# A change to a kernel

A Trainium2 kernel in raw Bass. Each change is traced through the code before it is run; then its result is given, and at the end why.

## The inputs

From the reference program:

~~~python
D_MODEL = 1024
BATCH = 1
SEQ = 512
DEPTH = 1
DEC_BATCH = 8
DEC_SEQ = 4
PAST_LEN = 256
PAGE_SIZE = 128
D_RNN = D_MODEL
RNN_BLOCKS = 16
RNN_BLOCK_W = D_RNN // RNN_BLOCKS
CONV_W = 4
LRU_C = 8.0
N_HEADS = 8
HEAD_DIM = 64
ATT_W = N_HEADS * HEAD_DIM
IDX_HEADS = 8
IDX_DIM = 64
TOPK_MAX = 256
QBLOCK = 128
N_BUCKETS = 32
MAX_DISTANCE = 128
D_FF = ((-(-8 * D_MODEL // 3) + 255) // 256) * 256
P_DIM = 256
EPS = 1e-6
IN_WIDTHS = (D_RNN, D_RNN, ATT_W, ATT_W, ATT_W, IDX_HEADS * IDX_DIM, IDX_DIM, IDX_HEADS, D_MODEL, D_MODEL)
D_IN = sum(IN_WIDTHS)
kernel_name = 'hybrid_rglru_dsa_decoder_step'
~~~

The reference program's inputs, by name, type and shape:

~~~text
x_prompt: float32 [1, 512, 1024]
x_sample: float32 [8, 4, 1024]
p_prompt: float32 [1, 1, 512, 256]
p_sample: float32 [1, 8, 4, 256]
cache_k: float32 [1, 20, 128, 8, 64]
cache_v: float32 [1, 20, 128, 8, 64]
cache_idx_k: float32 [1, 20, 128, 64]
state_rglru_h: float32 [1, 8, 1024]
state_conv: float32 [1, 8, 3, 1024]
page_table: int32 [8, 2]
rel_bias: float32 [32, 8]
norm_mix: float32 [1, 1024]
w_in: float32 [1, 1024, 6216]
conv_w: float32 [1, 4, 1024]
conv_b: float32 [1, 1024]
w_rg_a: float32 [1, 16, 64, 64]
b_rg_a: float32 [1, 1024]
w_rg_x: float32 [1, 16, 64, 64]
b_rg_x: float32 [1, 1024]
lru_lambda: float32 [1, 1024]
w_rnn_out: float32 [1, 1024, 1024]
w_att_out: float32 [1, 512, 1024]
w_o: float32 [1, 1024, 1024]
norm_ffn: float32 [1, 1024]
w_ffn_gate: float32 [1, 1024, 2816]
w_ffn_up: float32 [1, 1024, 2816]
w_ffn_down: float32 [1, 2816, 1024]
norm_ple: float32 [1, 1024]
w_ple_gate: float32 [1, 1024, 1024]
w_ple_proj: float32 [1, 256, 1024]
norm_final: float32 [1024]
~~~

## The kernel

This version passes the check below. Parts that the changes do not touch are left out, as marked.

~~~python
from contextlib import ExitStack
import numpy as np
import concourse.bass as bass
from concourse import mybir
F32 = mybir.dt.float32
F32R = mybir.dt.float32r
I32 = mybir.dt.int32
ALU = mybir.AluOpType
ACT = mybir.ActivationFunctionType
P = 128
D = 1024
DC = D // P
SEQ = 512
NB = 8
NJ = 4
NS = NB * NJ
T = SEQ + NS
HT = T // 2
TT = SEQ // P
NH = 8
HD = 64
ATT = NH * HD
HP = NH // 2
PG = 128
# ... lines 25 to 34 left out
LW = 640
LR = 32
# ... lines 37 to 42 left out
RING = 4
UC = 8
# ... lines 45 to 50 left out
FA = 12
FFN_HALVES = ((0, FA), (FA, FC - FA))
R_MIX, R_FFN, R_PLE, R_FIN, R_CW, R_CB, R_BA, R_BX, R_LAM, R_SC, R_SH = 0, 1, 2, 3, 4, 8, 9, 10, 11, 12, 36
NR = 44
C_CP, C_CS, C_HP, C_HS, NC = 0, 3, 27, 28, 36
W_AT = dict(xr=0, gr=D, q=2 * D, k=2 * D + ATT, v=2 * D + 2 * ATT, iq=2 * D + 3 * ATT,
            ik=2 * D + 4 * ATT, ga=2 * D + 4 * ATT + HD + NH, gb=3 * D + 4 * ATT + HD + NH)
def plan_tiles():
# ... lines 59 to 77 left out
            tiles += [square("gate", f, "w_ffn_gate", "h"), square("up", f, "w_ffn_up", "h")]
# ... lines 79 to 83 left out
    tiles += [square("pg", j, "w_ple_gate", "h") for j in range(DC)]
    return tiles
TILES = plan_tiles()
UNITS = [(t, k, u) for t, (_, _, us) in enumerate(TILES) for k, u in enumerate(us)]
FIRST = {}
for _n, (_t, _k, _u) in enumerate(UNITS):
    FIRST.setdefault(TILES[_t][:2] if TILES[_t][0] != "down" else ("down", TILES[_t][1], UNITS[_n][2][1] >= FA), _n)
FIRST_TILE = {}
for _t, (_k, _j, _u) in enumerate(TILES):
    FIRST_TILE.setdefault(_k, _t)
NTH = {}
for _t, (_k, _j, _u) in enumerate(TILES):
    NTH[(_k, _j, _k == "down" and _u[0][1] >= FA)] = _t
LAST_UNIT = {t: n for n, (t, _, _) in enumerate(UNITS)}
STEPS = NH * TT
PAIRS = STEPS // 2
def head_of(s):
    return 2 * (s // (2 * TT)) + s % 2
def block_of(s):
    return s // 2 % TT
# ... lines 104 to 110 stand in the diff
    for b in range(NB - 1):
        jobs += [("kts", b, 0), ("kts", b, 1)]
    jobs += [("vout", t) for t in range(TT + 1)] + [("kts", NB - 1, 0), ("kts", NB - 1, 1)]
    jobs += [("smask", 0), ("smask", 1)]
    for c in range(DC):
        jobs += [("gate", c, 0, 0), ("gate", c, 0, 1), ("gate", c, 1, 0), ("gate", c, 1, 1)]
        if c == 0:
            jobs += ["spt", "spn"]
    jobs.append("so")
    for s in range(STEPS):
        jobs.append(("qk", s))
        if s == 3:
            jobs += ["st_a", "st_b"]
    jobs += [("p", t) for t in range(TT + 1)]
    jobs += [("ss", 1), ("ss", 2), ("ss", 3)]
    return jobs
AUX = {name: n for n, name in enumerate(plan_aux())}
# ... lines 128 to 135 left out
def hybrid_decoder_step(nc, a, o):
# ... lines 137 to 139 left out
    def place(name, shape, dt=F32, over=None, plus=0):
        size = 4 * int(np.prod(shape[1:]))
        if over is None:
            spot[name] = free[0]
            free[0] += (size + 31) // 32 * 32
        else:
            spot[name] = spot[over] + plus
        assert spot[name] + size <= 229344, (name, spot[name] + size - 229344)
        return nc.alloc_sbuf_tensor_at(name, shape, dt, offset=spot[name])
    wraw = place("wraw", [P, RING, UC, P])
    whi = place("whi", [P, RING, UC, P], F32R)
    wlo = place("wlo", [P, RING, UC, P], F32R)
    h_hi = place("h_hi", [P, DC, T], F32R)
    h_lo = place("h_lo", [P, DC, T], F32R)
    act_hi = place("act_hi", [P, FA, T], F32R)
    act_lo = place("act_lo", [P, FA, T], F32R)
    x = place("x", [P, DC, T])
    qT = place("qT", [P, HP, T])
    kT = place("kT", [P, HP, T])
    vtok = place("vtok", [P, TT, ATT])
    iqT = place("iqT", [P, HP, T])
# ... lines 161 to 165 left out
    ident = place("ident", [P, P])
    ones = place("ones", [P, P])
# ... lines 168 to 171 left out
    stat = place("stat", [P, 64])
    sstat = place("sstat", [P, 8])
    top8 = place("top8", [P, 8])
    pt = place("pt", [1, NB * NPG], I32)
    hmul = [place(f"hmul{i}", [P, T]) for i in range(2)]
# ... lines 177 to 183 stand in the diff
    prm = place("prm", [NR, D], F32, "act_lo", 17408)
# ... lines 185 to 191 stand in the diff
    sel = place("sel", [NS, 2, P], F32, "act_hi", 6400)
    selT = place("selT", [P, 2, NS], F32, "act_hi", 7424)
    hm = place("hm", [P, NB // 2, NH], F32, "act_hi", 7680)
    iwsc = place("iwsc", [P, NB // 2, NH], F32, "act_hi", 7808)
    iktok = place("iktok", [P, TT + 1, HD + NH], F32, "act_hi", 7936)
    vT = place("vT", [P, HP, T], F32, "x", 4 * T * (DC - HP))
    ktok = [place(f"ktok{i}", [P, ATT], F32, "act_lo", 2048 * i) for i in range(2)]
    kpg = [place(f"kpg{i}", [P, NPG, ATT], F32, "act_hi", 17408 + 4096 * i) for i in range(2)]
    kts = [place(f"kts{i}", [P, HP, PAST], F32, "act_lo", at) for i, at in enumerate((17920, 22016, 4096, 8192))]
# ... lines 201 to 203 left out
    qbd = place("qbd", [P, HP, NB, NS], F32, "act_hi", 13312)
    vpg = kpg + [place("vpg2", [P, NPG, ATT], F32, "kts0"), place("vpg3", [P, NPG, ATT], F32, "qbd")]
    own = [place(f"own{i}", [P, ATT], F32, "act_lo", 17920 + 2048 * i) for i in range(2)]
    selT2 = place("selT2", [P, 2, NS], F32, "iqT", 4 * DC * 2 * P)
    bias_s = place("bias_s", [P, SK], F32, "ikw")
    bias_n = place("bias_n", [P, NJ], F32, "ikw", 1152)
    bd = place("bd", [P, DC, 2, P], F32, "iqT")
# ... lines 211 to 230 left out
    sqt = [place(f"sqt{i}", [P, T], F32, "iqT", 2176 * (1 + i)) for i in range(2)]
    spread = place("spread", [P, TT + 1, P], F32, "vtok", 4 * T * (PD // P))
    ytok = place("ytok", [P, TT + 1, D], F32, "act_hi")
    psD = nc.alloc_psum_tensor("psD", [P, 4, 512], F32)
    psX = [nc.alloc_psum_tensor(f"psX{i}", [P, 512], F32)[:] for i in range(2)]
    held = nc.alloc_psum_tensor("held", [P, 2, 512], F32)
    psX += [held[:, 0, :], held[:, 1, :]]
    lines_d = nc.dram_tensor("bias_lines", [NH, LR, LW], F32, kind="Internal").ap()
    x_d = nc.dram_tensor("x_saved", [P, DC * T], F32, kind="Internal").ap()
    ctx = ExitStack()
    with ctx:
        def sem(name):
            return ctx.enter_context(nc.semaphore(name))
        def sems(name, n):
            return [sem(f"{name}{i}") for i in range(n)]
        w_loaded = sems("w_loaded", RING)
        w_hi, w_lo, w_used = sem("w_hi"), sem("w_lo"), sem("w_used")
        tile_read = sems("tile_read", 2)
        aux_done, aux_read = sem("aux_done"), sems("aux_read", 2)
        x_in, prm_in, page_in, idxp_in = sems("x_in", TT + 1), sem("prm_in"), sem("page_in"), sem("idxp_in")
        small_in, bd_in, bias_in = sem("small_in"), sem("bd_in"), sem("bias_in")
        kpg_in, th_in, p_in, x_back = sems("kpg_in", 2), sems("th_in", 2), sem("p_in"), sem("x_back")
# ... lines 253 to 261 stand in the diff
        rs_ok, ss_copied, masked_in = sem("rs_ok"), sem("ss_copied"), sem("masked_in")
        topk_ok, topk_s_ok, mask_ok = sem("topk_ok"), sem("topk_s_ok"), sem("mask_ok")
        qbd_ok, slogit_q, sexp_ok, sp_ok = sem("qbd_ok"), sem("slogit_q"), sem("sexp_ok"), sem("sp_ok")
        spv_q, own_ok, so_hi = sem("spv_q"), sem("own_ok"), sem("so_hi")
        lru_a, lru_v, bd_zero, xe_ok, tap0 = sem("lru_a"), sem("lru_v"), sem("bd_zero"), sem("xe_ok"), sem("tap0")
        xc_ok, q_lru, sqrt_ok, u_ok, hs_ok = sem("xc_ok"), sem("q_lru"), sem("sqrt_ok"), sem("u_ok"), sem("hs_ok")
        decay_ok, h0_ok, st_ok, u_w = sem("decay_ok"), sem("h0_ok"), sem("st_ok"), sem("u_w")
        dec_ok = sem("dec_ok")
        yt_ok, y_hi, y_lo = sem("yt_ok"), sem("y_hi"), sem("y_lo")
        tm_ok, exp_ok, p_ok, tr_done = sem("tm_ok"), sem("exp_ok"), sem("p_ok"), sem("tr_done")
        pT_ok, pv_done, o_hi, o_lo = sem("pT_ok"), sem("pv_done"), sem("o_hi"), sem("o_lo")
        m_t, m_hi, m_lo, p_hi_ok = sem("m_t"), sem("m_hi"), sem("m_lo"), sem("p_hi_ok")
        f_hi, f_lo, xf_ok, fs_v, fs_a = sem("f_hi"), sem("f_lo"), sem("xf_ok"), sem("fs_v"), sem("fs_a")
        y_turned, y_half = sem("y_turned"), sems("y_half", 2)
        def tiles_of(kind):
            return [t for t, (k, _, _) in enumerate(TILES) if k == kind]
        def acc(t):
            s = 2 * (t % 2)
            return psD[:, s:s + 2, 0:HT]
        def two(ap):
            return ap.rearrange("p (a b) -> p a b", a=2)
        def seqs(ap):
            return ap.rearrange("p (b c) -> p b c", c=ST)
        def bank(job):
            return psX[AUX[job] % 2]
# ... lines 287 to 289 left out
        def ffn_iterations(eng, pairs, body):
            body(0)
            with eng.Fori(1, pairs // 2 - 1) as it:
                body(it)
            body(pairs // 2 - 1)
        def chunk(tensor, c):
            return tensor[:, c, :] if isinstance(c, int) else tensor[:, bass.ds(c, 1), :].rearrange("p o t -> p (o t)")
        def got_tile(eng, t, it=0):
            eng.wait_ge(w_used, LAST_UNIT[t] + 1 + 4 * it)
        def got_job(eng, job):
            eng.wait_ge(aux_done, AUX[job] + 1)
        def read_job(ins, job):
            return ins.then_inc(aux_read[AUX[job] % 2], 1)
        def read_tile(ins, t):
            return ins.then_inc(tile_read[t % 2], 1)
        def job_read(eng, job):
            n = AUX[job]
            eng.wait_ge(aux_read[n % 2], n // 2 + 1)
        def tile_is_read(eng, kind, j, last=False, it=0):
            t = NTH[(kind, j, last)]
            eng.wait_ge(tile_read[t % 2], t // 2 + 1 + 2 * it)
        def all_read(eng, kind, n):
            tile_is_read(eng, kind, n - 2)
            tile_is_read(eng, kind, n - 1)
# ... lines 314 to 320 stand in the diff
            elif k == 1:
                tile_is_read(eng, "down", c, True)
            else:
                eng.wait_ge(xn_ok, c + 1)
# ... lines 325 to 330 stand in the diff
            def load(n, it=0):
                _, _, (w, r0, rc, c0, cc, _, _) = UNITS[n]
                if n >= RING:
                    sp.wait_ge(w_lo, n - RING + 1 + 4 * it)
                columns = slice(c0, c0 + cc) if isinstance(it, int) else bass.ds(c0 + 2 * P * it, cc)
                src = a[w][0, P * r0:P * (r0 + rc), columns].rearrange("(c p) n -> p c n", p=P)
                sp.dma_start(wraw[:, n % RING, 0:rc, 0:cc], src).then_inc(w_loaded[n % RING], 16)
            def pages(dst, pool, b, got):
                for g in range(NPG):
# ... lines 340 to 356 stand in the diff
            sp.dma_start(relb[:], a["rel_bias"]).then_inc(small_in, 16)
            sp.wait_ge(page_in, 16)
            for b in range(NB):
                for g in range(NPG):
                    page = sp.value_load(pt[0:1, NPG * b + g:NPG * b + g + 1], min_val=0, max_val=n_pool - 1)
                    src = a["cache_idx_k"][0, bass.ds(page, 1)].rearrange("o s d -> (o s) d")
# ... lines 363 to 370 stand in the diff
            job_read(sp, "lines_a")
            job_read(sp, "lines_b")
            sp.dma_start(lines_d, lines[:].unsqueeze(1).broadcast_to([NH, LR, LW])).then_inc(lines_saved, 16)
            load(8)
            job_read(sp, "ik")
# ... lines 376 to 379 left out
            for n in range(9, 13):
                load(n)
# ... lines 382 to 388 left out
            for n in range(13, 16):
                load(n)
# ... lines 391 to 430 left out
            for h in range(NH):
                if h >= 2:
                    sp.wait_ge(tm_ok, 2 * TT * (h // 2))
                for p0 in range(0, P, LR):
                    src = bass.AP(tensor=lines_d.tensor, offset=LW * LR * h + P - 1 - p0, ap=[[LW - 1, LR], [1, SEQ]])
                    sp.dma_start(th[h % 2][p0:p0 + LR, :], src).then_inc(th_in[h % 2], 16)
# ... lines 437 to 482 left out
        def _(act):
# ... lines 484 to 489 left out
            def round_weights(n, it=0):
                if n >= len(UNITS):
                    return
                _, _, (_, _, rc, _, cc, _, _) = UNITS[n]
                act.wait_ge(w_loaded[n % RING], 16 * (n // RING + 1 + it))
                if n >= RING:
# ... lines 496 to 546 stand in the diff
                if n == U["ik"]:
                    for k in range(4):
                        got_job(act, ("iks", k))
                        dst = iks[:, 2 * k:2 * k + 2, :].rearrange("p b s -> p (b s)")
                        read_job(sc.copy(dst, bank(("iks", k))), ("iks", k))
            t = tiles_of("ik")[0]
            got_tile(act, t)
            link(sc.copy(two(ikw[0:HD + NH, :]), acc(t)[0:HD + NH]))
            sc.copy(two(ik2[0:HD, :]), acc(t)[0:HD])
            read_tile(sc.copy(two(ik2[HD:P, :]), acc(t)[0:HD]), t)
            round_weights(n + RING)
            n += 1
            def index_relu(s):
                got_job(act, ("idx", s))
# ... lines 561 to 563 left out
                read_job(sc.activation(relu[s % 2][:, 0:w], bank(("idx", s))[:, 0:w], ACT.Relu, scale=HD ** -0.5),
                         ("idx", s))
            def key_rows(t):
                rows = P if t < TT else NS
                got_job(act, ("kout", t))
# ... lines 569 to 579 left out
            def past_keys(b):
                for g in range(NPG):
# ... lines 582 to 585 left out
                    src = bank(("kts", b, g))[:].rearrange("p (m s) -> p m s", s=PG)
# ... lines 587 to 625 left out
            def conv_line(c, t):
# ... lines 627 to 636 left out
                sc.copy(xe[s][:, CW - 1:CW - 1 + HT], ps[:, 0, :]).then_inc(xe_ok, 1)
                sc.copy(xe[s][:, CW - 1 + HT:S0], ps[:, 1, 0:SEQ - HT]).then_inc(xe_ok, 1)
# ... lines 639 to 642 left out
                sc.activation(xc[s][:], xe[s][:, 0:EO], ACT.Identity, scale=prmT[:, c, R_CW:R_CW + 1],
                              bias=prmT[:, c, R_CB:R_CB + 1]).then_inc(tap0, 1)
            def gates(c, which):
# ... lines 646 to 655 left out
                for g, dst in (((0, rq[s]), (1, ig[s]))[which],):
                    for k in range(2):
                        job = ("gate", c, g, k)
# ... lines 659 to 691 left out
            def y_upper(c):
# ... lines 693 to 695 left out
                sc.copy(act_hi[:, c, :], hmul[c % 2][:]).then_inc(y_hi, 1)
# ... lines 697 to 728 left out
            def attend_exp(s):
                w = P * (block_of(s) + 1)
                job_read(act, ("qk", s))
                sc.activation(pr[s % 3][:, 0:w], pr[s % 3][:, 0:w], ACT.Exp, bias=stat[:, 24 + s % 2:25 + s % 2],
                              scale=-1.0, accum_out=stat[:, 26 + s % 2:27 + s % 2]).then_inc(exp_ok, 1)
# ... lines 734 to 742 left out
            def attend_out_hi(m):
                act.wait_ge(pv_done, TT * (m + 1))
                sc.copy(act_hi[:, 8 + m, 0:SEQ], psX[3][:]).then_inc(o_hi, 1)
# ... lines 746 to 774 left out
            def upper(dst, k, hi_ok, scale=1.0):
                sc.activation(dst, hmul[k % 2][:], ACT.Copy, scale=scale).then_inc(hi_ok, 1)
# ... lines 777 to 857 left out
            for j in range(DC):
# ... lines 859 to 865 left out
                if j >= 1:
                    square(2, j - 1)
                    sc.activation(pp[:, j - 1, :], x[:, j - 1, :], ACT.Copy,
                                  scale=prmT[:, j - 1, R_FIN:R_FIN + 1]).then_inc(xf_ok, 1)
            square(2, DC - 1)
            sc.activation(pp[:, DC - 1, :], x[:, DC - 1, :], ACT.Copy,
                          scale=prmT[:, DC - 1, R_FIN:R_FIN + 1]).then_inc(xf_ok, 1)
            row_root(3)
            act.wait_ge(fs_a, 3)
            for t in range(TT + 1):
                rows = P if t < TT else NS
                i = y_order.index((t, 0))
                act.wait_ge(y_turned, i + 1)
                sc.activation(ytok[0:rows, t, 0:512], y_bank[i][0:rows, :], ACT.Copy,
                              scale=stat[0:rows, 48 + t:49 + t]).then_inc(y_half[0], 1)
        @block.vector
        def _(dve):
# ... lines 883 to 886 left out
                ins.then_inc(dve_step, 1)
                dve.wait_ge(dve_step, steps[0])
            def inverse_mean(ap, src):
                link(v.tensor_scalar(ap, src, 1.0 / D, EPS, ALU.mult, ALU.add))
# ... lines 891 to 936 stand in the diff
                read_job(v.tensor_copy(lines[:, w * k:w * (k + 1)], bank(job)[0:NH, 0:w]), job)
            got_job(dve, "selT")
            read_job(v.tensor_copy(selT[:].rearrange("p g c -> p (g c)"), bank("selT")[:, 0:2 * NS]), "selT")
            dve.wait_ge(lru_a, 1)
# ... lines 941 to 967 left out
            src = bank("ik")[:, 0:(TT + 1) * kw].rearrange("p (t c) -> p t c", c=kw)
            link(v.tensor_copy(iktok[:, 0:TT, :], src[:, 0:TT, :]))
            read_job(v.tensor_copy(iktok[0:NS, TT, :], src[0:NS, TT, :]), "ik")
# ... lines 971 to 1003 left out
            dve.wait_ge(pool_const, 2)
            link(v.tensor_reduce(stat[:, 32:32 + NH], hm[:].rearrange("p b h -> p h b"), mybir.AxisListType.X,
                                 ALU.add))
            for g in range(2):
                src = bank("iwcol")[:, NH * g:NH * (g + 1)].unsqueeze(1).broadcast_to([P, NB // 2, NH])
# ... lines 1009 to 1040 left out
            for g in range(2):
                job = ("smask", g)
# ... lines 1043 to 1052 left out
            def sample_own():
                dve.wait_ge(spv_q, 2)
                head = stat[:, 32:32 + NH].unsqueeze(2).broadcast_to([P, NH, HD])
                for g in range(2):
                    v.tensor_tensor(own[g][:].rearrange("p (h d) -> p h d", h=NH),
                                    psX[2 + g].rearrange("p (h d) -> p h d", h=NH), head, ALU.mult).then_inc(own_ok, 1)
# ... lines 1059 to 1123 left out
            def attend_out_lo(m):
                dve.wait_ge(o_hi, m + 1)
                v.tensor_tensor(act_lo[:, 8 + m, 0:SEQ], psX[3][:], act_hi[:, 8 + m, 0:SEQ].bitcast(F32),
                                ALU.subtract).then_inc(o_lo, 1)
# ... lines 1128 to 1150 left out
            def lower(dst, k, hi, hi_ok, lo_ok):
                dve.wait_ge(hi_ok, k + 1)
                v.tensor_tensor(dst, hmul[k % 2][:], hi.bitcast(F32), ALU.subtract).then_inc(lo_ok, 1)
            def merged_lower(k):
                dve.wait_ge(m_hi, k + 1)
                v.scalar_tensor_tensor(act_lo[:, k, :], hmul[k % 2][:], 0.5, act_hi[:, k, :].bitcast(F32),
                                       ALU.mult, ALU.subtract).then_inc(m_lo, 1)
# ... lines 1158 to 1190 left out
            def row_factor(k):
                job = ("ss", k)
# ... lines 1193 to 1216 left out
            def gated(k, it, f):
                t = NTH[("up", k, False)]
                tile_is_read(dve, "gate", k, it=it)
# ... lines 1220 to 1226 left out
                if not (isinstance(f, int) and f == 0):
                    dve.wait_ge(f_hi, k + 2 * it)
                    v.tensor_tensor(chunk(act_lo, f - 1), hmul[(k - 1) % 2][:], chunk(act_hi, f - 1).bitcast(F32),
                                    ALU.subtract).then_inc(f_lo, 1)
# ... lines 1231 to 1252 left out
                tile_is_read(dve, "pg", j)
# ... lines 1254 to 1265 left out
            for t in range(TT + 1):
                rows = P if t < TT else NS
                i = y_order.index((t, 1))
                dve.wait_ge(y_turned, i + 1)
                v.tensor_scalar(ytok[0:rows, t, 512:D], y_bank[i][0:rows, :], stat[0:rows, 48 + t:49 + t],
                                None, ALU.mult).then_inc(y_half[1], 1)
        @block.gpsimd
        def _(pool):
            g_ = nc.gpsimd
# ... lines 1275 to 1278 left out
                pool.wait_ge(pool_step, steps[0])
            def lower_weights(n, it=0):
                if n >= len(UNITS):
                    return
                _, _, (_, _, rc, _, cc, _, _) = UNITS[n]
# ... lines 1284 to 1296 stand in the diff
                pool.wait_ge(y_hi, c + 1)
                if c == 0:
                    pool.wait_ge(ktok_out[0], 16 * 3)
                    pool.wait_ge(ktok_out[1], 16 * 2)
                if c == 5:
                    pool.wait_ge(spv_q, 2)
                g_.tensor_tensor(act_lo[:, c, :], hmul[c % 2][:], act_hi[:, c, :].bitcast(F32), ALU.subtract)\
                    .then_inc(y_lo, 1)
            def causal(ap, fill):
                return g_.affine_select(out=ap, in_=ap, compare_op=ALU.is_ge, fill=fill, base=0,
                                        pattern=[[-1, P]], channel_multiplier=1)
            def own_new_keys(ap, fill):
                v = ap.rearrange("p (b j) -> p b j", j=NJ)
                link(g_.affine_select(out=v, in_=v, compare_op=ALU.is_ge, fill=fill, base=0,
                                      pattern=[[-NJ, NB], [-1, NJ]], channel_multiplier=1))
                return g_.affine_select(out=v, in_=v, compare_op=ALU.is_ge, fill=fill, base=NJ - 1,
                                        pattern=[[NJ, NB], [0, NJ]], channel_multiplier=-1)
            link(g_.memset(ident[:], 0.0))
            g_.affine_select(out=ident[:], in_=ident[:], compare_op=ALU.not_equal, fill=1.0, base=0,
                             pattern=[[-1, P]], channel_multiplier=1).then_inc(ident_ok, 1)
            g_.memset(stat[:], 1.0).then_inc(pool_const, 1)
# ... lines 1318 to 1331 stand in the diff
                                  pattern=[[-NJ, NB], [0, NH], [-1, NJ]], channel_multiplier=1))
            link(g_.memset(hm[:], 1.0))
            link(g_.affine_select(out=hm[:], in_=hm[:], compare_op=ALU.is_ge, fill=0.0, base=0,
                                  pattern=[[-NS, NB // 2], [-NJ, NH]], channel_multiplier=1))
            g_.affine_select(out=hm[:], in_=hm[:], compare_op=ALU.is_ge, fill=0.0, base=NJ - 1,
                             pattern=[[NS, NB // 2], [NJ, NH]], channel_multiplier=-1).then_inc(pool_const, 1)
# ... lines 1338 to 1344 stand in the diff
                        dst = iqbd[rows].rearrange("p b (m h j) -> p b m h j", h=2, j=NJ)[:, :, :, h, :]
                        src = iqT[rows, :, SEQ:T].rearrange("p m (b j) -> p b m j", j=NJ)
                        for m in range(HP):
                            g_.tensor_copy(dst[:, :, m, :], src[:, :, m, :]).then_inc(iqbd_ok, 1)
                        pool.wait_ge(iqbd_ok, HP * (h + 1))
# ... lines 1350 to 1353 left out
                if n == U["xr"] - 1:
                    pool.wait_ge(x_saved, 16)
                    for s in range(2):
                        ins = g_.memset(xe[s][:, 0:CW - 1], 0.0)
# ... lines 1358 to 1361 left out
                if n == FIRST[("gate", 0)] - 1:
                    for c in pool_lowers:
                        norm_lo(1, c)
                if U["ga"] <= n < U["gb"]:
                    for s in (2 * (n - U["ga"]), 2 * (n - U["ga"]) + 1):
# ... lines 1367 to 1375 left out
                        g_.tensor_tensor(tm[s % 2][:, 0:w], th[h % 2][:, SEQ - w:SEQ], m[:], ALU.add).then_inc(tm_ok, 1)
# ... lines 1377 to 1384 left out
                if n == U["q"] + HP + 1:
# ... lines 1386 to 1389 left out
                    for h in range(2):
                        rows = slice(HD * h, HD * (h + 1))
                        for m in range(HP):
                            c0 = NJ * (2 * m + h)
                            g_.tensor_copy(qbd[rows, m, :, c0:c0 + NJ],
                                           qT[rows, m, SEQ:T].rearrange("p (b j) -> p b j", j=NJ)).then_inc(qbd_ok, 1)
                        pool.wait_ge(qbd_ok, HP * (h + 1))
                    job_read(pool, ("idx", NH * (TT - 1) - 1))
                    g_.memset(bd[:], 0.0).then_inc(bd_zero, 1)
# ... lines 1399 to 1410 left out
            for f0, fn in FFN_HALVES:
# ... lines 1412 to 1414 left out
                def four_units(it):
                    for u in range(4):
                        if isinstance(it, int):
                            at_unit(n + 4 * it + u)
                        else:
                            lower_weights(n + 4 + u + RING, it - 1)
# ... lines 1421 to 1426 left out
        def _(pe):
            te = nc.tensor
            def start_job(job):
                n = AUX[job]
                if n >= 2:
                    pe.wait_ge(aux_read[n % 2], n // 2)
                return bank(job)
            def end_job(ins):
                return ins.then_inc(aux_done, 1)
            def turn(out, src):
                rows = src.shape[0]
                return te.transpose(out, src, ident[0:rows, 0:rows])
            operands = {"h": (h_hi, h_lo), "y": (act_hi, act_lo), "m": (act_hi, act_lo), "f": (act_hi, act_lo),
# ... lines 1440 to 1449 stand in the diff
                    pe.wait_ge(o_lo, c + 1)
                    job_read(pe, "so")
                elif n == U["wo"]:
                    pe.wait_ge(m_lo, c + 1)
                elif n == U["pp"]:
                    job_read(pe, ("p", TT - 1))
                    job_read(pe, ("p", TT))
                elif n in (FIRST[("down", 0, False)], FIRST[("down", 0, False)] + 1):
                    pe.wait_ge(f_lo, c + 1)
                elif n in (FIRST[("down", 0, True)], FIRST[("down", 0, True)] + 1):
                    pe.wait_ge(f_lo, FA + c + 1)
            def run(n, it=0, begin=0, end=UC):
                t, part, (_, _, rc, _, cc, operand, k0) = UNITS[n]
                parts = len(TILES[t][2])
                s = n % RING
# ... lines 1465 to 1471 stand in the diff
                else:
                    hi, lo = operands[operand][0][:], operands[operand][1][:]
                for c in range(begin, min(rc, end)):
                    wait_operand(n, k0 + c)
                    for w, m in ((whi, hi), (whi, lo), (wlo, hi)):
                        for half in range(2):
                            ins = te.matmul(psD[0:cc, b0 + half, 0:HT], w[:, s, c, 0:cc],
                                            m[:, k0 + c, HT * half:HT * (half + 1)],
                                            start=(part == 0 and c == 0 and w is whi and m is hi),
                                            stop=(part == parts - 1 and c == rc - 1 and w is wlo))
                if end >= rc:
                    ins.then_inc(w_used, 1)
            def run_around(n, work):
                half = UNITS[n][2][2] // 2
# ... lines 1486 to 1524 stand in the diff
                b = start_job(("iks", n))
                for k in range(4):
                    ins = turn(b[:, P * k:P * (k + 1)], idxp[:, 4 * n + k].rearrange("p r d -> p (r d)"))
                end_job(ins)
            pe.wait_ge(small_in, 32)
            w = LW // 2
            for k, job in enumerate(("lines_a", "lines_b")):
                b = start_job(job)
                end_job(te.matmul(b[0:NH, 0:w], relb[:], onehot[:, w * k:w * (k + 1)], start=True, stop=True))
            b = start_job("selT")
            pe.wait_ge(pool_const, 2)
            for g in range(2):
                ins = turn(b[:, NS * g:NS * (g + 1)], sel[:, g, :])
            end_job(ins)
            run(U["ik"])
            run(U["q"], end=4)
            tile_is_read(pe, "ik", 0)
            b = start_job("ik")
            kw = HD + NH
            for t in range(TT + 1):
                c0, c1 = (P * t, P * (t + 1)) if t < TT else (SEQ, T)
                ins = turn(b[0:c1 - c0, kw * t:kw * (t + 1)], ikw[0:kw, c0:c1])
# ... lines 1547 to 1549 left out
            def index_dots(s):
                i, h = 1 + s // NH, s % NH
                job = ("idx", s)
# ... lines 1553 to 1850 left out
    arrays, ins, outs = {}, {}, {}
# ... lines 1852 to 1855 left out
        ins[name] = nc.dram_tensor(f"in_{name}", array.shape, _mybir.dt.from_np(array.dtype),
                                   kind="ExternalInput").ap()
# ... lines 1858 to 1862 left out
~~~

## The check

Each version is built for the chip and then run in the instruction-level simulator with its race detector on. The run must end, and the outputs must be finite and agree with the reference within bounds. A version can fail by a data race, a semaphore race, a deadlock, NaN or inf, wrong values, a read of memory that it has not written, or a refusal by the build. The simulator fills memory that was never written with NaN and refuses most reads of bytes that still belong to an earlier tile. The race detector takes semaphore waits and drains, with what follows from them, as order. Queue order serves between TensorE's matmuls and transposes, except in the row-tile case below; on another engine it does not order a compute instruction's write after an earlier compute instruction's read, whatever the distance. It also counts as data races, when nothing orders them, two engines on one PSUM bank and 32-partition quadrant, reads included; two matmuls from different row tiles of one tiling mode into one bank and quadrant; and two Pool instructions in which different Q7 cores both read or both write the same 16 partitions, the cores being counted from each operand's start partition. A wait on an engine's compute instruction covers its earlier compute instructions. Most reads of SBUF or PSUM bytes last written under another tensor's name are refused, padding included.

## Change 1, to the kernel above

~~~diff
--- before.py
+++ after.py
@@ -104,7 +104,8 @@
 OWN_CHUNK = 6
 OROW_CHUNK = 5
 def plan_aux():
-    jobs = ["prm", "xs", ("x", 0), ("x", 1), "rstd_a", "rstd_b"] + [("x", c) for c in range(2, DC)]
+    jobs = ["gain", ("x", 0, 0), ("x", 0, 1), ("x", 1, 0), ("x", 1, 1), "xns"]
+    jobs += [("x", 2, 0), ("x", 2, 1), ("x", 3, 0), ("x", 3, 1), "xs", "prm"]
     jobs += [("iks", n) for n in range(4)] + ["lines_a", "lines_b", "selT"]
     jobs += ["ik"] + [("idx", s) for s in range(NH * (TT - 1))] + ["iwcol", "sidx"]
     jobs += [("kout", t) for t in range(TT + 1)]
@@ -177,7 +178,6 @@
     tail = place("tail", [P, 1144])
     nbuf = hmul + [place(f"nbuf{i}", [P, T], F32, "tail", 4 * T * i) for i in range(2)]
     xtok = place("xtok", [P, TT + 1, D], F32, "act_hi")
-    rb0 = place("rb0", [P, T], F32, "act_hi", 20480)
     lines = place("lines", [NH, LW], F32, "act_hi", 22656)
     idxp = place("idxp", [P, NB * NPG, 2, HD], F32, "act_lo")
     iks = place("iks", [P, NB, PAST], F32, "act_lo", 8192)
@@ -185,7 +185,9 @@
     onehot = place("onehot", [NBUCK, LW], F32, "act_lo", 21504)
     relb = place("relb", [NBUCK, NH], F32, "act_lo", 24064)
     junk = place("junk", [P, D], F32, "iqT")
-    diag = place("diag", [P, TT + 1, P], F32, "iqT", 4096)
+    xn = place("xn", [P, TT + 1, D], F32, "qT")
+    gain = place("gain", [P, DC], F32, "tail", 4 * T)
+    xns = place("xns", [P, DC, NS], F32, "tail")
     relu = [place(f"relu{i}", [P, SEQ], F32, "act_lo", 17920 + 2048 * i) for i in range(2)]
     iqbd = place("iqbd", [P, NB, NS], F32, "act_hi")
     rs_s = place("rs_s", [P, 2, SK], F32, "act_hi", 4096)
@@ -253,9 +255,12 @@
         vpg_in = sems("vpg_in", 4)
         lines_saved, x_saved = sem("lines_saved"), sem("x_kept")
         out_done, ktok_out = sem("out_done"), sems("ktok_out", 2)
+        gain_in, w_first = sem("gain_in"), sem("w_first")
+        xn_v, xn_p, xns_ok, xns_hi, xns_lo = sem("xn_v"), sem("xn_p"), sem("xns_ok"), sem("xns_hi"), sem("xns_lo")
+        h0_turned, h0_hi, h0_lo = sem("h0_turned"), sem("h0_hi"), sem("h0_lo")
         ident_ok, ones_ok, pool_const = sem("ident_ok"), sem("ones_ok"), sem("pool_const")
         dve_step, pool_step, act_step = sem("dve_step"), sem("pool_step"), sem("act_step")
-        sq_done, rstd_v, rstd_a, diag_ok = sem("sq_done"), sem("rstd_v"), sem("rstd_a"), sem("diag_ok")
+        sq_done, rstd_v, rstd_a = sem("sq_done"), sem("rstd_v"), sem("rstd_a")
         n_t, n_hi, n_lo_v, n_lo_p = sem("n_t"), sem("n_hi"), sem("n_lo_v"), sem("n_lo_p")
         xn_ok, sq_ok, sqacc_ok, spread_ok, rb_ok = sem("xn_ok"), sem("sq_ok"), sem("sqacc_ok"), sem("spread_ok"), sem("rb_ok")
         idx_acc, iqbd_ok, iwcol_ok, sdots = sem("idx_acc"), sem("iqbd_ok"), sem("iwcol_ok"), sem("sdots")
@@ -314,7 +319,7 @@
         dve_lowers, pool_lowers = (0, 1, 2, 4, 6), (3, 5, 7)
         def norm_is_split(eng, k, c):
             s, mine = (n_lo_v, dve_lowers) if c in dve_lowers else (n_lo_p, pool_lowers)
-            eng.wait_ge(s, len(mine) * k + mine.index(c) + 1)
+            eng.wait_ge(s, len(mine) * (k - 1) + mine.index(c) + 1)
         def x_is_new(eng, k, c):
             if k == 0:
                 tile_is_read(eng, "wo", c)
@@ -325,6 +330,14 @@
         U = {k: FIRST[(k, 0)] for k in ("iq", "ik", "q", "k", "v", "xr", "ga", "gb", "wo", "pp", "pg")}
         U["pp2"] = FIRST[("pp", DC // 2)]
         h_last = (0, U["wo"], FIRST[("down", 0, True)])
+        start_order = (TT, 0, 1, 2, 3)
+        pool_scales = (TT, 0, 1)
+        def turned_chunk(c):
+            return (psX[2], psX[3], psD[:, 2, :], psD[:, 3, :])[c % 4]
+        def raw_rows(t, k):
+            return x[:, 4 * k:4 * k + 4, P * t:P * (t + 1)]
+        def raw_bank(t, k):
+            return bank(("x", t, k)).rearrange("p (c s) -> p c s", s=P)
         block = ctx.enter_context(nc.Block())
         @block.sync
         def _(sp):
@@ -340,17 +353,21 @@
                     page = sp.value_load(pt[0:1, NPG * b + g:NPG * b + g + 1], min_val=0, max_val=n_pool - 1)
                     src = a[pool][0, bass.ds(page, 1)].rearrange("o s h d -> (o s) (h d)")
                     sp.dma_start(dst[:, g, :], src).then_inc(got, 16)
+            sp.dma_start(xtok[0:NS, TT, :], a["x_sample"].rearrange("b j d -> (b j) d")).then_inc(x_in[TT], 16)
             for t in range(TT):
                 sp.dma_start(xtok[:, t, :], a["x_prompt"][0, P * t:P * (t + 1), :]).then_inc(x_in[t], 16)
-            sp.dma_start(xtok[0:NS, TT, :], a["x_sample"].rearrange("b j d -> (b j) d")).then_inc(x_in[TT], 16)
-            for row, name in ((R_MIX, "norm_mix"), (R_FFN, "norm_ffn"), (R_PLE, "norm_ple"), (R_CB, "conv_b"),
+                if t == 0:
+                    sp.dma_start(prm[R_MIX:R_MIX + 1, :], a["norm_mix"]).then_inc(gain_in, 16)
+            load(0)
+            load(1)
+            for row, name in ((R_FFN, "norm_ffn"), (R_PLE, "norm_ple"), (R_CB, "conv_b"),
                               (R_BA, "b_rg_a"), (R_BX, "b_rg_x"), (R_LAM, "lru_lambda")):
                 sp.dma_start(prm[row:row + 1, :], a[name]).then_inc(prm_in, 16)
             sp.dma_start(prm[R_FIN:R_FIN + 1, :], a["norm_final"].rearrange("(o d) -> o d", o=1)).then_inc(prm_in, 16)
             sp.dma_start(prm[R_CW:R_CW + CW, :], a["conv_w"][0]).then_inc(prm_in, 16)
             sp.dma_start(prm[R_SC:R_SH, :], a["state_conv"][0].rearrange("b i d -> (b i) d")).then_inc(prm_in, 16)
             sp.dma_start(prm[R_SH:NR, :], a["state_rglru_h"][0]).then_inc(prm_in, 16)
-            for n in range(RING):
+            for n in range(2, RING):
                 load(n)
             sp.dma_start(pt[:], a["page_table"].rearrange("(o b) g -> o (b g)", o=1)).then_inc(page_in, 16)
             sp.dma_start(onehot[:], a["bias_onehot"]).then_inc(small_in, 16)
@@ -363,8 +380,8 @@
                     sp.dma_start(idxp[:, NPG * b + g], src.unsqueeze(1).broadcast_to([PG, 2, HD])).then_inc(idxp_in, 16)
                 if b == NB // 2 - 1:
                     load(RING)
-            job_read(sp, ("x", DC - 2))
-            job_read(sp, ("x", DC - 1))
+            job_read(sp, ("x", 3, 1))
+            job_read(sp, "xs")
             sp.dma_start(x_d, x[:].rearrange("p c t -> p (c t)")).then_inc(x_saved, 16)
             for n in range(RING + 1, 8):
                 load(n)
@@ -496,51 +513,60 @@
                     act.wait_ge(w_used, n - RING + 1 + 4 * it)
                 sc.copy(whi[:, n % RING, 0:rc, 0:cc], wraw[:, n % RING, 0:rc, 0:cc]).then_inc(w_hi, 1)
             def norm_hi(k, c):
-                act.wait_ge(n_t, DC * k + c + 1)
-                if k and c == 0:
+                act.wait_ge(n_t, DC * (k - 1) + c + 1)
+                if c == 0:
                     act.wait_ge(w_used, h_last[k])
                 sc.copy(h_hi[:, c, :], nbuf[c % 4][:]).then_inc(n_hi, 1)
             def root(dst, src, signal):
                 sc.activation(dst, src, ACT.Sqrt).then_inc(signal, 1)
-            for t in range(TT + 1):
+            def start_square(i):
+                t = start_order[i]
                 rows = P if t < TT else NS
                 act.wait_ge(x_in[t], 16)
-                if t:
-                    act.wait_ge(sq_done, t)
-                else:
-                    act.wait_ge(pool_const, 1)
+                if i:
+                    act.wait_ge(sq_done, i)
                 sc.activation(junk[0:rows, :], xtok[0:rows, t, :], ACT.Square,
                               accum_out=stat[0:rows, t:t + 1]).then_inc(sq_done, 1)
+            def start_root(i):
+                t = start_order[i]
+                rows = P if t < TT else NS
+                act.wait_ge(rstd_v, i + 1)
+                root(stat[0:rows, 16 + t:17 + t], stat[0:rows, 8 + t:9 + t], rstd_a)
+            act.wait_ge(pool_const, 1)
+            sc.activation(stat[:, 32:33], stat[:, 33:34], ACT.Sqrt)
+            start_square(0)
+            start_square(1)
+            start_root(0)
+            start_square(2)
+            start_root(1)
+            start_square(3)
+            start_root(2)
+            start_square(4)
+            start_root(3)
+            act.wait_ge(xns_ok, 1)
+            sc.copy(h_hi[:, :, SEQ:T], xns[:]).then_inc(xns_hi, 1)
+            start_root(4)
+            round_weights(0)
+            job_read(act, "gain")
+            for c in range(DC):
+                act.wait_ge(h0_turned, c + 1)
+                sc.activation(h_hi[:, c, 0:SEQ], turned_chunk(c), ACT.Copy, scale=gain[:, c:c + 1]).then_inc(h0_hi, 1)
+            act.wait_ge(w_hi, 2)
+            round_weights(2)
+            for t in (2, 3):
+                got_job(act, ("x", t, 0))
+                read_job(sc.copy(raw_rows(t, 0), raw_bank(t, 0)), ("x", t, 0))
+            got_job(act, "xs")
+            read_job(sc.copy(x[:, :, SEQ:T], bank("xs")[:, 0:DC * NS].rearrange("p (c s) -> p c s", s=NS)), "xs")
+            round_weights(3)
             got_job(act, "prm")
             read_job(sc.copy(prmT[:], bank("prm")[:, 0:DC * NR].rearrange("p (c r) -> p c r", r=NR)), "prm")
-            act.wait_ge(rstd_v, 2)
-            root(stat[:, 16:16 + TT + 1], stat[:, 8:8 + TT + 1], rstd_a)
-            got_job(act, "xs")
-            read_job(sc.copy(x[:, :, SEQ:T], bank("xs")[:, 0:DC * NS].rearrange("p (c s) -> p c s", s=NS)), "xs")
-            def x_chunk(c):
-                got_job(act, ("x", c))
-                read_job(sc.copy(x[:, c, 0:SEQ], bank(("x", c))), ("x", c))
-            x_chunk(0)
-            round_weights(0)
-            round_weights(1)
-            x_chunk(2)
-            x_chunk(4)
-            x_chunk(5)
-            norm_hi(0, 0)
-            x_chunk(6)
-            norm_hi(0, 1)
-            x_chunk(7)
-            for c in range(2, DC):
-                if c in (3, 7):
-                    round_weights(2 + c // 7)
-                norm_hi(0, c)
             job_read(act, "prm")
             link(sc.activation(lru[:, 0, :], prmT[:, :, R_LAM], ACT.Abs))
             sc.activation(lru[:, 1, :], lru[:, 0, :], ACT.Exp, scale=-1.0).then_inc(lru_a, 1)
             n = 0
             for t in tiles_of("iq"):
                 got_tile(act, t)
-                act.wait_ge(diag_ok, 2)
                 read_tile(sc.copy(two(iqT[:, t, :]), acc(t)), t)
                 round_weights(n + RING)
                 n += 1
@@ -891,46 +917,59 @@
                 return v.reciprocal(ap, ap)
             def norm_scale(k, c, gain, factor):
                 if c >= 4:
-                    dve.wait_ge(n_hi, DC * k + c - 3)
+                    dve.wait_ge(n_hi, DC * (k - 1) + c - 3)
                     norm_is_split(dve, k, c - 4)
                 v.scalar_tensor_tensor(two(nbuf[c % 4][:]), two(x[:, c, :]), prmT[:, c, gain:gain + 1], factor,
                                        ALU.mult, ALU.mult).then_inc(n_t, 1)
             def norm_lo(k, c):
-                dve.wait_ge(n_hi, DC * k + c + 1)
+                dve.wait_ge(n_hi, DC * (k - 1) + c + 1)
                 v.tensor_tensor(h_lo[:, c, :], nbuf[c % 4][:], h_hi[:, c, :].bitcast(F32), ALU.subtract)\
                     .then_inc(n_lo_v, 1)
             def norm(k, gain, factor):
                 for c in range(DC):
-                    if k == 0:
-                        job_read(dve, ("x", c))
                     norm_scale(k, c, gain, factor)
                     if c % 2:
                         norm_lo(k, c - 1)
                     if c == 1:
                         norm_lo(k, c)
             v.memset(ones[:], 1.0).then_inc(ones_ok, 1)
-            dve.wait_ge(ident_ok, 2)
-            dve.wait_ge(sq_done, TT + 1)
-            inverse_mean(stat[:, 8:8 + TT + 1], stat[:, 0:TT + 1]).then_inc(rstd_v, 2)
-            dve.wait_ge(rstd_a, 1)
-            for t in range(TT):
-                ins = v.tensor_scalar(diag[:, t, :], ident[:], stat[:, 16 + t:17 + t], None, ALU.mult)
-            ins.then_inc(diag_ok, 1)
-            v.tensor_scalar(diag[0:NS, TT, 0:NS], ident[0:NS, 0:NS], stat[0:NS, 16 + TT:17 + TT], None, ALU.mult)\
-                .then_inc(diag_ok, 1)
-            got_job(dve, ("x", 1))
-            read_job(v.tensor_copy(x[:, 1, 0:SEQ], bank(("x", 1))), ("x", 1))
-            got_job(dve, "rstd_a")
-            read_job(v.tensor_copy(rb0[:, 0:SEQ], bank("rstd_a")), "rstd_a")
-            got_job(dve, "rstd_b")
-            read_job(v.tensor_copy(rb0[:, SEQ:T], bank("rstd_b")[:, 0:NS]), "rstd_b")
-            got_job(dve, ("x", 3))
-            read_job(v.tensor_copy(x[:, 3, 0:SEQ], bank(("x", 3))), ("x", 3))
-            job_read(dve, "rstd_a")
-            job_read(dve, "rstd_b")
-            job_read(dve, "prm")
-            job_read(dve, "xs")
-            norm(0, R_MIX, two(rb0[:]))
+            def start_inverse(i):
+                t = start_order[i]
+                rows = P if t < TT else NS
+                dve.wait_ge(sq_done, i + 1)
+                inverse_mean(stat[0:rows, 8 + t:9 + t], stat[0:rows, t:t + 1]).then_inc(rstd_v, 1)
+            def start_scale(i):
+                t = start_order[i]
+                dve.wait_ge(rstd_a, i + 1)
+                v.tensor_scalar(xn[:, t, :], xtok[:, t, :], stat[:, 16 + t:17 + t], None, ALU.mult).then_inc(xn_v, 1)
+            def raw_out(t, k):
+                got_job(dve, ("x", t, k))
+                read_job(v.tensor_copy(raw_rows(t, k), raw_bank(t, k)), ("x", t, k))
+            start_inverse(0)
+            got_job(dve, "gain")
+            read_job(v.tensor_copy(gain[:], bank("gain")[:, 0:DC]), "gain")
+            start_inverse(1)
+            raw_out(0, 0)
+            raw_out(0, 1)
+            start_inverse(2)
+            raw_out(1, 0)
+            raw_out(1, 1)
+            start_inverse(3)
+            got_job(dve, "xns")
+            job_read(dve, "gain")
+            read_job(v.tensor_tensor(xns[:], bank("xns")[:, 0:DC * NS].rearrange("p (c s) -> p c s", s=NS),
+                                     gain[:].unsqueeze(2).broadcast_to([P, DC, NS]), ALU.mult), "xns")
+            start_scale(3)
+            dve.wait_ge(xns_hi, 1)
+            v.tensor_tensor(h_lo[:, :, SEQ:T], xns[:], h_hi[:, :, SEQ:T].bitcast(F32), ALU.subtract).then_inc(xns_lo, 1)
+            start_inverse(4)
+            start_scale(4)
+            for c in range(DC):
+                dve.wait_ge(h0_hi, c + 1)
+                v.scalar_tensor_tensor(h_lo[:, c, 0:SEQ], turned_chunk(c), gain[:, c:c + 1],
+                                       h_hi[:, c, 0:SEQ].bitcast(F32), ALU.mult, ALU.subtract).then_inc(h0_lo, 1)
+            raw_out(2, 1)
+            raw_out(3, 1)
             for k, job in enumerate(("lines_a", "lines_b")):
                 got_job(dve, job)
                 w = LW // 2
@@ -1284,13 +1323,17 @@
                 s = n % RING
                 pool.wait_ge(w_hi, n + 1 + 4 * it)
                 parts = 4 if U["xr"] + RING <= n < U["ga"] + RING else 1
+                if n == 0:
+                    parts = 4
                 for k in range(parts):
                     r0, r1 = rc * k // parts, rc * (k + 1) // parts
                     ins = g_.tensor_tensor(wlo[:, s, r0:r1, 0:cc], wraw[:, s, r0:r1, 0:cc],
                                            whi[:, s, r0:r1, 0:cc].bitcast(F32), ALU.subtract)
+                    if n == 0 and k < 3:
+                        ins.then_inc(w_first, 1)
                 ins.then_inc(w_lo, 1)
             def norm_lo(k, c):
-                pool.wait_ge(n_hi, DC * k + c + 1)
+                pool.wait_ge(n_hi, DC * (k - 1) + c + 1)
                 g_.tensor_tensor(h_lo[:, c, :], nbuf[c % 4][:], h_hi[:, c, :].bitcast(F32), ALU.subtract)\
                     .then_inc(n_lo_p, 1)
             def y_lower(c):
@@ -1318,14 +1361,20 @@
             g_.memset(iwtok[:], 0.0).then_inc(ident_ok, 1)
             link(g_.memset(mask0[:], 0.0))
             link(causal(mask0[:], OFF))
+            for i, t in enumerate(pool_scales):
+                rows = P if t < TT else NS
+                pool.wait_ge(rstd_a, i + 1)
+                g_.tensor_scalar(xn[0:rows, t, :], xtok[0:rows, t, :], stat[0:rows, 16 + t:17 + t], None, ALU.mult)\
+                    .then_inc(xn_p, 1)
             lower_weights(0)
+            pool.wait_ge(w_loaded[1], 16)
+            pool.wait_ge(w_hi, 1)
+            g_.tensor_copy(whi[:, 1, :, :], wraw[:, 1, :, :]).then_inc(w_hi, 1)
             lower_weights(1)
-            for i, c in enumerate(pool_lowers):
-                norm_lo(0, c)
-                if i != 1:
-                    lower_weights(2 + i // 2)
-            job_read(pool, ("x", DC - 2))
-            job_read(pool, ("x", DC - 1))
+            lower_weights(2)
+            lower_weights(3)
+            job_read(pool, ("x", 3, 1))
+            job_read(pool, "xs")
             link(g_.memset(sel[:], 0.0))
             v = sel[:].rearrange("p g (b h j) -> p (g b) h j", b=NB // 2, h=NH)
             link(g_.affine_select(out=v, in_=v, compare_op=ALU.not_equal, fill=1.0, base=0,
@@ -1338,7 +1387,6 @@
             def at_unit(n):
                 if n == U["q"] + 1:
                     all_read(pool, "iq", HP)
-                    pool.wait_ge(n_t, DC)
                     link(g_.memset(iqbd[:], 0.0))
                     for h in range(2):
                         rows = slice(HD * h, HD * (h + 1))
@@ -1440,10 +1488,17 @@
                         "p": (p_hi, p_lo)}
             def wait_operand(n, c):
                 kind = TILES[UNITS[n][0]][0]
-                firsts = (0, FIRST[("gate", 0)], U["pg"])
+                firsts = (FIRST[("gate", 0)], U["pg"])
                 if n in firsts:
-                    k = firsts.index(n)
-                    norm_is_split(pe, k, c)
+                    norm_is_split(pe, 1 + firsts.index(n), c)
+                elif n == 0:
+                    if c == 0:
+                        pe.wait_ge(xns_lo, 1)
+                    pe.wait_ge(h0_lo, c + 1)
+                    if c < 6:
+                        pe.wait_ge(w_first, c // 2 + 1)
+                    else:
+                        pe.wait_ge(w_lo, 1)
                 elif n == U["ga"] + 1:
                     pe.wait_ge(y_lo, c + 1)
                 elif n == U["gb"] + 1:
@@ -1465,7 +1520,8 @@
                 if begin == 0:
                     if part == 0 and t >= 2:
                         pe.wait_ge(tile_read[t % 2], t // 2 + 2 * it)
-                    pe.wait_ge(w_lo, n + 1 + 4 * it)
+                    if not (isinstance(it, int) and n == 0):
+                        pe.wait_ge(w_lo, n + 1 + 4 * it)
                 b0 = 2 * (t % 2)
                 if operand == "o":
                     hi, lo = act_hi[:, 8:FA, :], act_lo[:, 8:FA, :]
@@ -1486,39 +1542,50 @@
                 run(n, end=half)
                 work()
                 run(n, begin=half)
-            def x_chunk(c):
-                x_bank = start_job(("x", c))
-                if c == 0:
-                    for t in range(TT):
-                        pe.wait_ge(x_in[t], 16)
-                for t in range(TT):
-                    ins = turn(x_bank[:, P * t:P * (t + 1)], xtok[:, t, P * c:P * (c + 1)])
+            def raw_turn(t):
+                pe.wait_ge(x_in[t], 16)
+                for k in range(2):
+                    b = start_job(("x", t, k))
+                    for c in range(4):
+                        ins = turn(b[:, P * c:P * (c + 1)], xtok[:, t, P * (4 * k + c):P * (4 * k + c + 1)])
+                    end_job(ins)
+            def sample_turn(job, src):
+                b = start_job(job)
+                for c in range(DC):
+                    ins = turn(b[:, NS * c:NS * (c + 1)], src[0:NS, TT, P * c:P * (c + 1)])
                 end_job(ins)
             pe.wait_ge(ident_ok, 1)
-            pe.wait_ge(prm_in, 16 * 11)
+            b = start_job("gain")
+            pe.wait_ge(gain_in, 16)
+            for c in range(DC):
+                ins = turn(b[:, c:c + 1], prm[R_MIX:R_MIX + 1, P * c:P * (c + 1)])
+            end_job(ins)
+            raw_turn(0)
+            raw_turn(1)
+            pe.wait_ge(xn_p, 1)
+            sample_turn("xns", xn)
+            pe.wait_ge(xn_p, len(pool_scales))
+            pe.wait_ge(xn_v, TT + 1 - len(pool_scales))
+            for c in range(DC):
+                if c >= 4:
+                    pe.wait_ge(h0_lo, c - 3)
+                for t in range(TT):
+                    ins = turn(turned_chunk(c)[:, P * t:P * (t + 1)], xn[:, t, P * c:P * (c + 1)])
+                ins.then_inc(h0_turned, 1)
+                if c >= 2:
+                    run(0, begin=c - 2, end=c - 1)
+            run(0, begin=DC - 2)
+            raw_turn(2)
+            raw_turn(3)
+            pe.wait_ge(x_in[TT], 16)
+            sample_turn("xs", xtok)
+            run(1)
+            pe.wait_ge(prm_in, 16 * 10)
             b = start_job("prm")
             for c in range(DC):
                 ins = turn(b[:, NR * c:NR * (c + 1)], prm[:, P * c:P * (c + 1)])
             end_job(ins)
-            b = start_job("xs")
-            pe.wait_ge(x_in[TT], 16)
-            for c in range(DC):
-                ins = turn(b[:, NS * c:NS * (c + 1)], xtok[0:NS, TT, P * c:P * (c + 1)])
-            end_job(ins)
-            for c in range(2):
-                x_chunk(c)
-            b = start_job("rstd_a")
-            pe.wait_ge(ones_ok, 1)
-            pe.wait_ge(diag_ok, 2)
-            for t in range(TT):
-                ins = te.matmul(b[:, P * t:P * (t + 1)], ones[:], diag[:, t, :], start=True, stop=True)
-            end_job(ins)
-            b = start_job("rstd_b")
-            end_job(te.matmul(b[:, 0:NS], ones[0:NS, :], diag[0:NS, TT, 0:NS], start=True, stop=True))
-            for c in range(2, DC):
-                x_chunk(c)
-            run(0)
-            for n in range(1, U["ik"]):
+            for n in range(2, U["ik"]):
                 run(n)
             pe.wait_ge(idxp_in, 16 * NB * NPG)
             for n in range(4):
~~~

### Trace

1. Hunks in order.
- `plan_aux`: new head of the job list. gain 0, ("x",0,0) 1, ("x",0,1) 2, ("x",1,0) 3, ("x",1,1) 4, xns 5, ("x",2,0) 6, ("x",2,1) 7, ("x",3,0) 8, ("x",3,1) 9, xs 10, prm 11. Jobs alternate psX[0]/psX[1].
- Placement: `rb0` and `diag` go. `xn` lies over qT, `gain` at tail+2176, `xns` at tail+0.
- Semaphores: adds gain_in, w_first, xn_v, xn_p, xns_ok, xns_hi, xns_lo, h0_turned, h0_hi, h0_lo, and drops diag_ok.
- `norm_is_split`: the count base becomes k - 1.
- Helpers: start_order (4,0,1,2,3), pool_scales (4,0,1), turned_chunk over psX[2], psX[3], psD banks 2 and 3, raw_rows, raw_bank.
- Sync: sample rows first, norm_mix on gain_in, loads 0 and 1 early, x save behind jobs 9 and 10.
- ACT: squares and roots per row block, a copy of xns to h_hi, eight scaled copies to h_hi, raw copies, weight rounding.
- DVE: inverses, gain, raw copies, xns product, two scales, h_lo.
- Pool: w_first parts, three scales, whi slot 1, and no norm 0.
- PE: unit 0 waits per chunk. The start is now gain, raw turns, xns, turned chunks, unit 0, more raw turns, xs, unit 1, prm.

2. Space and aliases. xn is 5*1024*4 = 20480 bytes per partition. qT and kT hold 8704 each, 17408 together, so xn takes 3072 bytes of vtok (8192) as well. gain ends at 2176+32 and xns at 1024, inside tail's 4576. Is xn read where nothing wrote it? Block 4 is written and read on rows 0:NS only. Blocks 0 and 1 are written by Pool, 2 and 3 by DVE (`start_scale(3)` is t=2, `start_scale(4)` is t=3), each on 128 rows. Every block has a writer.

3. Gain path. PE waits ident_ok 1 and gain_in 16, then turns eight one-row slices into bank 0 columns 0 to 7. DVE does `got_job(dve, "gain")`, copies, and adds to aux_read[0]. The later uses wait `job_read(dve, "gain")` and `job_read(act, "gain")`, both aux_read[0] >= 1. The prm transfers left on prm_in are 6+4 = 10, which agrees with `16 * 10`.

4. Aux banks. Job 2 waits aux_read[0] >= 1 (gain), job 3 waits aux_read[1] >= 1, job 5 waits aux_read[1] >= 2, and all of these reads are on DVE. Does DVE block before them? Its sequence is start_inverse(0), gain, start_inverse(1), raw_out(0,0), raw_out(0,1), start_inverse(2), raw_out(1,0), raw_out(1,1), start_inverse(3). The inverses need sq_done 1 to 4.

5. ACT's start against DVE's. start_square(0) needs x_in[4]; start_square(i) needs sq_done >= i, which also orders the overwrites of junk. start_root(i) needs rstd_v >= i+1. ACT runs square 0, 1, root 0, square 2, root 1, square 3, root 2, square 4, root 3. DVE's start_inverse(3) needs sq_done 4, given by square 3, ahead of root 3. So both proceed: rstd_v reaches 4, sq_done 5, rstd_a 4. The stat columns differ per block, and each reader waits on the count of its own block. The extra Sqrt reads stat column 33 after pool_const 1, behind the memset, and writes column 32.

6. Pool meanwhile scales block 4 at rstd_a 1, block 0 at 2 and block 1 at 3, so xn_p gets to 3. `pe.wait_ge(xn_p, 1)` lets job xns run: eight 32-column turns from xn rows 0:32. aux_done reaches 6.

7. The next ACT lines are `act.wait_ge(xns_ok, 1)` and then `sc.copy(h_hi[:, :, SEQ:T], xns[:]).then_inc(xns_hi, 1)`. Which instruction raises xns_ok? The writer of xns is `read_job(v.tensor_tensor(xns[:], ...), "xns")`. read_job is `ins.then_inc(aux_read[AUX[job] % 2], 1)`, so it raises aux_read[1] from 2 to 3 and nothing else.

8. Could another line raise it? In the added lines, xns_ok appears in its declaration and in ACT's wait. Nothing in the Pool, PE, sync or DVE hunks names it. end_job raises aux_done, start_scale raises xn_v, start_inverse raises rstd_v. The name is created by this diff, so the omitted lines, which the change does not touch, cannot refer to it. It stays 0 for the whole run.

9. Consequence. ACT halts before the h_hi copy. xns_hi stays 0. DVE does `start_scale(3)` (rstd_a is 4, enough), making xn_v 1, then stands at `dve.wait_ge(xns_hi, 1)`. start_root(4), start_inverse(4) and start_scale(4) never run. PE stands at `pe.wait_ge(xn_v, TT + 1 - len(pool_scales))`, a wait for 2 against 1. Pool stands in lower_weights(0) at w_hi >= 1, since round_weights(0) is behind ACT's halt. The sync queue soon finds w_lo >= 1 for load(4) unmet. Nothing outside these queues raises the missing count.

10. Would a race be reported before that? PE writes psX[0] and psX[1] only behind aux_read, and DVE reads them behind aux_done. ACT touches no PSUM before its halt. DVE's xn block 2 and Pool's blocks 4, 0 and 1 occupy distinct bytes. Raw rows of x are written in disjoint column ranges. xns and gain are disjoint in tail. The page-index rows go to act_lo 0 up to 8192, prm at 17408 to 21504, onehot from 21504: disjoint. No unordered pair shows in this prefix.

11. Remaining places, briefly. Turned chunk c reuses its bank at c >= 4 after h0_lo >= c-3, which covers both readers, since DVE's read follows h0_hi. Tile 1 takes psD banks 2 and 3 in run(1), after unit 0's last chunk waited h0_lo 8. w_hi goes ACT, then Pool behind `pool.wait_ge(w_hi, 1)`, then ACT behind `act.wait_ge(w_hi, 2)`: an ordered chain. The x save waits aux_read[1] >= 5 and aux_read[0] >= 6, covering jobs 1 to 10. These would hold if reached.

12. Weighing. The missing xns_ok increment is met on every schedule, early in the kernel, and stops ACT, then DVE, PE and Pool. No operand in the new lines looks illegal to build. The forecast is a deadlock.

Verdict before the run: it deadlocks (chance of passing: 2 in 100).

### Result

The version deadlocked.

~~~text
DeadlockException: Deadlock detected!
simulate(): machine quiescent with 48 timeline(s) still parked — deadlock:
  core 0 I-1333: parked on SemWait { wait: SyncWait { sync_type: semaphore, id: 142, ant_name: Some("xns_ok"), wait_mode: sem_ge_imm, wait_value: Some(1), wait_reg: None }, receive_overhead_ns: 8 }
  core 0 I-2898: parked on SemWait { wait: SyncWait { sync_type: semaphore, id: 143, ant_name: Some("xns_hi"), wait_mode: sem_ge_imm, wait_value: Some(1), wait_reg: None }, receive_overhead_ns: 7 }
[cut]
~~~

## Trying a fix

Steps 7 and 8 found this: I-1333 is parked on xns_ok 1, which nothing raises, and I-2898 on xns_hi 1, the follow-on in step 9. The product already raises aux_read[1] to 3, so job_read supplies ACT's missing order without a second increment.

~~~diff
--- before.py
+++ after.py
@@ -544,5 +544,5 @@
             start_square(4)
             start_root(3)
-            act.wait_ge(xns_ok, 1)
+            job_read(act, "xns")
             sc.copy(h_hi[:, :, SEQ:T], xns[:]).then_inc(xns_hi, 1)
             start_root(4)
~~~

Job xns is number 5, so ACT now waits for aux_read[1] >= 3, raised by the product that writes xns. Job 7's increment comes later, because PE starts that job only at count 3. ACT then raises xns_hi and the remaining start can proceed. No new count or space is added. The remaining risk is a fault hidden behind the halt, such as a left-out later wait that relied on a removed one; the printed chains look complete. Chance of passing: 85 in 100.

The patched version passed the check.

The run confirms that the wait on `aux_read[1]` lets the start finish with outputs within bounds; it was not run on a chip. The patch cures the fault and adds no order beyond the one the change needs, product before copy. `xns_ok` stays declared and unused, and could be dropped from its line. The forecast's hidden fault, a guess at left-out waits, did not show in the check.

## Why change 1 failed

The rule comes from the code: a `wait_ge` passes only if increments bring that very semaphore to the value. Before the change, ACT's copies into `h_hi` waited on `n_t`, which `norm_scale` raised by `.then_inc(n_t, 1)` on the instruction that wrote `nbuf`. On a chip (not run) the unmet wait could never be met either; the Trainium skill's page "Debugging Trainium Hangs" lists an unsatisfiable semaphore wait as a cause of hangs.

The trace in hindsight. The forecast of a deadlock was right. Steps 7 and 8 decided it, by asking what raises the awaited semaphore; step 9 followed the halt to the second parked wait. The recounts hold: `prm_in` is 6+4 = 10, `xn_v` is 1 against 2, and `xn` takes 3072 bytes of `vtok`. Step 8 spoke of left-out lines, but soundly, since the name did not exist before the change. Step 10 overstated one point: `start_job` waits on `aux_read` only from job 2 on, so jobs 0 and 1 are written without that wait; they are the first uses of their banks, and the forecast is unaffected. The deadlock could not settle the aliases and bank orders of steps 2 and 11; the patched version's pass agrees with them.

To carry over. When a change to a hand-synchronised kernel adds or alters waits, find for each of them the increments that bring that very semaphore to the awaited value; a helper such as `read_job` may already spend the producer's increment on another one.
